# A change to a kernel

A Trainium2 kernel in raw Bass. Each change is traced through the code before it is run; then its result is given, and at the end why.

## The inputs

From the reference program:

~~~python
D_MODEL = 1024
BATCH = 1
SEQ = 256
DEPTH = 2
N_A_LAYERS = DEPTH // 2
N_B_LAYERS = DEPTH - N_A_LAYERS
N_DENSE_LAYERS = (DEPTH + 1) // 2
N_MOE_LAYERS = DEPTH // 2
N_META = 16
RG_BLOCK_WIDTH = 128
D_RNN = (4 * D_MODEL // 3) // RG_BLOCK_WIDTH * RG_BLOCK_WIDTH
N_RG_BLOCKS = D_RNN // RG_BLOCK_WIDTH
CONV_WIDTH = 4
RG_C = 8.0
N_HEADS = D_MODEL // 64
QK_NOPE = 64
QK_ROPE = 32
V_HEAD = 64
KV_LORA = D_MODEL // 4
Q_LORA = 3 * D_MODEL // 8
ROPE_THETA = 10000.0
Q_BLOCK = 128
D_FF = 3 * D_MODEL
N_EXPERTS = 8
TOP_K = 2
E_FF = 7 * D_MODEL // 2
RMS_EPS = 1e-6
kernel_name = "yoco_rglru_mla_moe_hybrid"
~~~

The reference program's inputs, by name, type and shape:

~~~text
x: float32 [1, 256, 1024]
meta_tokens: float32 [16, 1024]
a_pre_norm: float32 [1, 1024]
a_w_in: float32 [1, 1024, 2560]
a_conv_w: float32 [1, 4, 1280]
a_conv_b: float32 [1, 1280]
a_gate_a_w: float32 [1, 10, 128, 128]
a_gate_a_b: float32 [1, 1280]
a_gate_x_w: float32 [1, 10, 128, 128]
a_gate_x_b: float32 [1, 1280]
a_lambda: float32 [1, 1280]
a_w_out: float32 [1, 1280, 1024]
a_post_norm: float32 [1, 1024]
kv_norm: float32 [1024]
kv_w_dkv: float32 [1024, 288]
kv_latent_norm: float32 [256]
kv_w_ukv: float32 [256, 2048]
b_pre_norm: float32 [1, 1024]
b_w_dq: float32 [1, 1024, 384]
b_q_norm: float32 [1, 384]
b_w_uq: float32 [1, 384, 1536]
b_w_o: float32 [1, 1024, 1024]
b_post_norm: float32 [1, 1024]
f_pre_norm: float32 [1, 1024]
f_w_gate_up: float32 [1, 1024, 6144]
f_w_down: float32 [1, 3072, 1024]
f_post_norm: float32 [1, 1024]
m_pre_norm: float32 [1, 1024]
m_router_w: float32 [1, 1024, 8]
m_router_b: float32 [1, 8]
m_w_gate_up: float32 [1, 8, 1024, 7168]
m_w_down: float32 [1, 8, 3584, 1024]
m_post_norm: float32 [1, 1024]
~~~

## The kernel

This version passes the check below. Parts that the changes do not touch are left out, as marked.

~~~python
from contextlib import ExitStack
import numpy as np
import concourse.bass as bass
from concourse import mybir
ALU = mybir.AluOpType
ACT = mybir.ActivationFunctionType
F32 = mybir.dt.float32
F32R = mybir.dt.float32r
I32 = mybir.dt.int32
AX_X = mybir.AxisListType.X
P = 128
D = 1024
KD = D // P
META, SEQ = 16, 256
T = META + SEQ
TB = [(0, 128), (128, 128), (256, 16)]
# ... lines 17 to 21 left out
QK = NOPE + ROPE
# ... lines 23 to 26 left out
NE, TOPK = 8, 2
EF = 3584
NT = 512
# ... lines 30 to 33 left out
RAW, SPLIT = 6, 3
# ... lines 35 to 72 left out
    for half in range(2):
# ... lines 74 to 79 left out
    for half in range(2):
# ... lines 81 to 132 left out
def yoco_kernel(nc, w, params, consts, gain_rows, x_tok, out):
    with ExitStack() as ctx:
        def sb(name, shape, dt=F32, stack=None):
            return (stack or ctx).enter_context(nc.sbuf_tensor(name, shape, dt))
        def sem(name):
            return ctx.enter_context(nc.semaphore(name))
# ... lines 139 to 143 left out
        small = sb("small", [P, 256])
        banks = [ctx.enter_context(nc.psum_tensor(f"bank{i}", [P, 512], F32)) for i in range(8)]
        def pr(name, c=None):
            a, b = PARAM[name]
            return par[:, a:b] if c is None else par[:, a + c:a + c + 1]
# ... lines 149 to 151 left out
        ident, ones, eps = cn("ident"), cn("ones"), pr("eps")
# ... lines 153 to 160 left out
        with ExitStack() as ph:
            x_in = sb("x_in", [P, 3, D], stack=ph)
# ... lines 163 to 175 left out
        with ExitStack() as ph:
# ... lines 177 to 186 left out
            v_tok = sb("v_tok", [P, 3, D], stack=ph)
            qT = sb("qT", [QK, 4, T], stack=ph)
            rope_a = sb("rope_a", [P, T], stack=ph)
            pT = sb("pT", [P, 2, 432], stack=ph)
        s_sb = mix.rearrange("p k n -> p (k n)")[:, 0:3 * 656].rearrange("p (h n) -> p h n", h=3)
        body.close()
        k_temp, rope_b = qT[:, 0, :], cq[:, 0, :]
# ... lines 194 to 201 stand in the diff
        eh_lo = sb("eh_lo", [P, KE, P], F32R)
        e_silu = sb("e_silu", [P, NT])
        e_h = sb("e_h", [P, 2, NT])
        y_exp = sb("y_exp", [P, D])
        sel = sb("sel", [P, 3, P], F32R)
        selT = sb("selT", [P, 3, P])
        grow = sb("grow", [P, D])
        rbias = sb("rbias", [P, NE])
        gw = sb("gw", [P, KD, NE])
# ... lines 211 to 217 stand in the diff
        pe_done = sem("pe_done")
        emptied = {"A": sem("emptied_by_act"), "V": sem("emptied_by_dve")}
        dve_step = sem("dve_step")
        sq_ready, root_taken, norm_f32, act_hi, act_lo, res_scaled, res_done = (
            sem("sq_ready"), sem("root_taken"), sem("norm_f32"), sem("act_hi"), sem("act_lo"), sem("res_scaled"),
            sem("res_done"))
        conv_done, xc_hi_done, xc_lo_done = sem("conv_done"), sem("xc_hi_done"), sem("xc_lo_done")
        lam_abs, lam_exp = sem("lam_abs"), sem("lam_exp")
        loga_ready, a_ready, root_in, root_done, scan_done = (
            sem("loga_ready"), sem("a_ready"), sem("root_in"), sem("root_done"), sem("scan_done"))
        gated, gelu_done = sem("gated"), sem("gelu_done")
        z_f32, z_hi, z_lo = sem("z_f32"), sem("z_hi"), sem("z_lo")
        fhi_done, flo_done = sem("fhi_done"), sem("flo_done")
# ... lines 231 to 238 stand in the diff
            sem("sel_done"), sem("x_hi_done"), sem("x_lo_done"), sem("selT_done"), sem("gate_done"))
# ... lines 240 to 246 stand in the diff
            sem("fin_sum"), sem("fin_std"), sem("fin_done"), sem("out_written"))
        c8 = small[:, 0:RB]
        lt = [small[:, 16 * k + 16:16 * k + 16 + RB] for k in range(6)]
        smax, nbias, rsum, rcp = (small[:, 112 + 16 * k:112 + 16 * k + 9] for k in range(4))
        mss, mrs = small[:, 192:195], small[:, 208:211]
        def rows(a):
# ... lines 253 to 257 left out
        def source(name, j):
            return {
# ... lines 260 to 269 left out
                "ukv": lambda: w_ukv[:, :, D * j:D * j + D],
# ... lines 271 to 278 left out
        step = {}
        block = ctx.enter_context(nc.Block())
        @block.tensor
        def _(pe):
            count = [0]
            def mark(ins, *keys):
                ins.then_inc(pe_done, 1)
                count[0] += 1
                for key in keys:
                    step[key] = count[0]
            def bank_of(name, j):
# ... lines 290 to 292 left out
                return banks[n % BANKS]
# ... lines 294 to 426 left out
            for g in range(4):
                wc = chunk("uq", g)
                for i, (name, m) in enumerate((("qn", 2 * g), ("qn", 2 * g + 1), ("qro", g), ("qsw", g))):
                    columns_tile(name, m, wc, P * i, (cq_hi, cq_lo), KQ, P, *([("chunk", CH[("uq", g)])] if i == 3 else []))
                for h in range(4 * g, 4 * g + 4):
# ... lines 432 to 435 left out
                    for b, (t0, n) in enumerate(TB):
                        ps = bank_of("s", (h, b))
                        mark(nc.tensor.matmul(ps[0:n, 0:SC[b][1]], qT[:, h % 4, t0:t0 + n], kT[:, h, 0:SC[b][1]],
# ... lines 439 to 457 left out
            for half in range(2):
                pe.wait_ge(res_done, RES["bo"] + 4 * half + 4)
                for b, (t0, n) in enumerate(TB):
                    for c in range(4):
                        last = nc.tensor.transpose(banks[2 * b + half][0:n, P * c:P * c + P],
                                                   hT[:, 4 * half + c, t0:t0 + n], ident)
                    mark(last, ("h_tok", b, half))
            pe.wait_ge(gw_done, 1)
            for b, (t0, n) in enumerate(TB):
                for k in range(KD):
                    last = nc.tensor.matmul(banks[6][0:n, NE * b:NE * b + NE], hT[:, k, t0:t0 + n], gw[:, k, :],
                                            start=(k == 0), stop=(k == KD - 1))
            mark(last, "logits")
            pe.wait_ge(assigned, 1)
            a = rt[:, 0, :]
            for b in range(3):
                for bb in range(b + 1):
                    last = nc.tensor.matmul(banks[7][:, NE * b:NE * b + NE], cn("tri") if bb == b else ones,
                                            a[:, NE * bb:NE * bb + NE], start=(bb == 0), stop=(bb == b))
            for bb in range(3):
                last = nc.tensor.matmul(banks[7][:, 3 * NE:4 * NE], ones, a[:, NE * bb:NE * bb + NE],
# ... lines 479 to 495 stand in the diff
            def expert(it):
                def emark(ins, *keys):
                    mark(ins, *(("e",) + key for key in keys))
                def echunk(c):
                    pe.wait_ge(lo_done, it * EC + (NC0 + c + 1))
                    s = (NC0 + c) % SPLIT
                    k = 4 if c < 4 * UT else 2
                    return [x[s][:].rearrange("p (k n) -> p k n", k=k) for x in (w_hi, w_lo)]
                pe.wait_ge(x_hi_done, it + 1)
                pe.wait_ge(x_lo_done, it + 1)
                def turn(j):
# ... lines 507 to 522 stand in the diff
                            c = 4 * j + 2 * g + kh
                            wc = echunk(c)
                            for k in range(4):
                                kk = 4 * kh + k
# ... lines 527 to 536 stand in the diff
                                                    start=(b == 0), stop=(b == 2))
                        emark(last, ("gate",))
                    if d == 3:
                        turn(UT - 1)
                    if d == 5:
                        pe.wait_ge(eh_lo_done, (it + 1) * UT)
                        for b in range(3):
                            last = nc.tensor.transpose(banks[6][:, P * b:P * b + P], sel[:, b, :].bitcast(F32), ident)
                        emark(last, ("selT",))
# ... lines 546 to 552 stand in the diff
                            ff = 2 * d + f
# ... lines 554 to 573 stand in the diff
            at(eng, "tile", TN[(name, j)])
# ... lines 575 to 580 stand in the diff
        def slot_free_in_loop(eng, it, c):
            if c >= SPLIT:
                at_expert(eng, it, "chunk", c - SPLIT)
            else:
                eng.wait_ge(pe_done, it * step["per_expert"] + (step[("e", "chunk", EC + c - SPLIT)] - step["per_expert"]))
        @block.sync
        def _(sp):
            sp.dma_start(con[:], consts).then_inc(in_const, 16)
            for b, (t0, n) in enumerate(TB):
                sp.dma_start(x_in[0:n, b, :], x_tok[t0:t0 + n, :]).then_inc(in_x, 16)
            sp.dma_start(par[:], params).then_inc(in_par, 16)
            for n, (name, j, cols) in enumerate(PLAN):
                if n >= RAW:
                    sp.wait_ge(lo_done, n - RAW + 1)
                src = source(name, j)
                sp.dma_start(raw[n % RAW][:, 0:cols].rearrange("p (k n) -> p k n", k=src.shape[1]), src)\
                    .then_inc(landed[n % RAW], 16)
            def expert_loads(it, e, chunks=EC):
                up = w["m_w_gate_up"][0, bass.ds(e, 1)].rearrange("a (k p) n -> p (a k) n", p=P)
                dn = w["m_w_down"][0, bass.ds(e, 1)].rearrange("a (k p) n -> p (a k) n", p=P)
                for c in range(chunks):
                    slot = (NC0 + c) % RAW
                    sp.wait_ge(lo_done, it * EC + (NC0 + c - RAW + 1))
                    if c < 4 * UT:
                        j, g, kh = c // 4, c // 2 % 2, c % 2
                        src = up[:, 4 * kh:4 * kh + 4, EF * g + NT * j:EF * g + NT * j + NT]
                    else:
                        f = 2 * (c - 4 * UT)
                        src = dn[:, f:f + 2, :]
                    sp.dma_start(raw[slot][:].rearrange("p (k n) -> p k n", k=src.shape[1]), src)\
                        .then_inc(landed[slot], 16)
            with sp.Fori(0, NE) as e:
                expert_loads(e, e)
            sp.wait_ge(rounds_ready, 1)
            rounds = sp.value_load(rounds_i[0:1, 0:1], min_val=1, max_val=3)
            with sp.If(rounds > 1):
                with sp.Fori(1, rounds) as r:
# ... lines 618 to 626 stand in the diff
        def _(pool):
            pool.wait_ge(krope_done, 1)
            at(pool, "tile", TN[("cq", KQ - 1)])
# ... lines 630 to 652 stand in the diff
            def ahead(n):
                while issued[0] <= min(n, NC0 - 1):
                    c = issued[0]
                    name, j, cols = PLAN[c]
                    act.wait_ge(landed[c % RAW], 16 * (c // RAW + 1))
                    slot_free(act, c)
                    src, dst = raw[c % RAW][:, 0:cols], w_hi[c % SPLIT]
                    dst = dst[:, 0:cols] if name not in ("dkr", "uq") else dst[:, :]
                    for d, s in pieces(name, source(name, j).shape[1], src, dst):
                        last = nc.scalar.copy(d, s)
                    last.then_inc(hi_done, 1)
                    issued[0] += 1
            def empty(name, j, dst, func=ACT.Copy, rows=None, **kw):
# ... lines 666 to 668 left out
            def empty_squared(name, m, dst, square):
                ps = at_tile(act, name, m)
                nc.scalar.activation(dst, ps[:, 0:T], ACT.Copy)
                nc.scalar.activation(square, ps[:, 0:T], ACT.Square).then_inc(emptied["A"], 1)
            def squares(after, n):
                for k in range(KD):
                    act.wait_ge(after, n + k + 1)
                    nc.scalar.activation(sq[:, k, :], hT[:, k, :], ACT.Square).then_inc(sq_ready, 1)
            def root(name):
                i, kn = NORM[name], NORMS[NORM[name]][1]
                at(act, "sum", name)
                nc.scalar.activation(rstd[:, i % 2, :], banks[6 + i % 2][:, 0:T], ACT.Sqrt, bias=eps,
                                     scale=1.0 / (kn * P)).then_inc(root_taken, 1)
            def rounded(name, dst, src, kn):
                for k in range(kn):
                    act.wait_ge(norm_f32, NORMED[name] + k + 1)
                    nc.scalar.copy(dst[:, k, 0:T], src[:, k, :]).then_inc(act_hi, 1)
# ... lines 686 to 692 left out
            nc.scalar.activation(lt[2], lt[1], ACT.Exp, scale=-1.0).then_inc(lam_exp, 1)
            for j in range(RB // 2):
# ... lines 695 to 697 left out
                for m in range(2 * j - 2, 2 * j) if j else ():
                    act.wait_ge(conv_done, m + 1)
                    nc.scalar.copy(xc_hi[:, m, :], xc[:, m, :]).then_inc(xc_hi_done, 1)
            for m in (RB - 2, RB - 1):
                act.wait_ge(conv_done, m + 1)
                nc.scalar.copy(xc_hi[:, m, :], xc[:, m, :]).then_inc(xc_hi_done, 1)
# ... lines 704 to 711 left out
            for half in range(2):
# ... lines 713 to 720 left out
                nc.scalar.activation(th, th, ACT.Sqrt, scale=-1.0).then_inc(root_done, 1)
# ... lines 722 to 740 left out
            def f_round(m):
                act.wait_ge(emptied["V"], EMPTIED[TN[("f_u", m)]])
                nc.scalar.copy(hid_hi[:, m, :], f_h[:, m % 4, :]).then_inc(fhi_done, 1)
# ... lines 744 to 777 left out
            for half in range(2):
                ahead(CH[("ukv", half)] + 2)
                for m in range(4 * half, 4 * half + 4):
                    ps = at_tile(act, "kn", m)
                    nc.scalar.copy(kT[0:NOPE, 2 * m, :], ps[0:NOPE, 0:T])
                    nc.scalar.copy(kT[0:NOPE, 2 * m + 1, :], ps[NOPE:P, 0:T]).then_inc(emptied["A"], 1)
                for b, (t0, n) in enumerate(TB):
                    empty("v", (b, half), v_tok[0:n, b, 512 * half:512 * half + 512], rows=slice(0, n))
            for h in range(HEADS + LAG + 2):
                if h < HEADS:
                    if h % 4 == 0:
                        g = h // 4
                        ahead(CH[("uq", g)] + 2)
                        for m in (2 * g, 2 * g + 1):
                            ps = at_tile(act, "qn", m)
                            i = 2 * (m % 2)
                            nc.scalar.copy(qT[0:NOPE, i, :], ps[0:NOPE, 0:T])
                            nc.scalar.copy(qT[0:NOPE, i + 1, :], ps[NOPE:P, 0:T]).then_inc(emptied["A"], 1)
                    act.wait_ge(max_done, h + 1)
                    for b, (t0, n) in enumerate(TB):
                        c, kn = SC[b]
                        i = 3 * (h % 3) + b
                        last = nc.scalar.activation(s_sb[0:n, h % 3, c:c + kn], s_sb[0:n, h % 3, c:c + kn], ACT.Exp,
                                                    bias=nbias[0:n, i:i + 1], scale=QK ** -0.5,
                                                    accum_out=rsum[0:n, i:i + 1])
                    last.then_inc(exp_done, 1)
                if LAG <= h < HEADS + LAG:
                    t = h - LAG
                    ps = at_tile(act, "pt", t)
                    if t >= 2:
                        at(act, "tile", TN[("o", t - 2)])
                    nc.scalar.copy(pT[:, t % 2, 0:416], ps[:, 0:416])
                    nc.scalar.copy(pT[0:META, t % 2, 416:432], ps[0:META, 416:432]).then_inc(emptied["A"], 1)
# ... lines 811 to 814 left out
                if h >= LAG + 3 and h % 2:
                    k = (h - LAG - 3) // 2
                    act.wait_ge(emptied["A"], EMPTIED[TN[("o", 2 * k + 1)]])
                    nc.scalar.copy(u_hi[:, k, :], sq[:, k, :]).then_inc(act_hi, 1)
# ... lines 819 to 822 left out
            def split(it, c, free):
                slot = (NC0 + c) % RAW
                act.wait_ge(landed[slot], it * (16 * EC // RAW) + 16 * ((NC0 + c) // RAW + 1))
                free()
                nc.scalar.copy(w_hi[(NC0 + c) % SPLIT][:], raw[slot][:]).then_inc(hi_done, 1)
            root("bo")
            for c in range(2):
# ... lines 830 to 859 stand in the diff
            def expert(it):
                for c in range(EC):
                    split(it, c + 2, lambda: slot_free_in_loop(act, it, c + 2))
                    if c % 4 == 0 and 1 <= c // 4 <= UT:
                        j = c // 4 - 1
# ... lines 865 to 871 stand in the diff
                        nc.scalar.copy(eh_hi[:, 4 * j:4 * j + 4, :],
                                       banks[6][:, :].rearrange("p (f n) -> p f n", f=4)).then_inc(eh_hi_done, 1)
                    if c == 4 * UT + 6:
                        at_expert(act, it, "selT")
# ... lines 876 to 882 stand in the diff
                for n in range(2):
                    nc.scalar.activation(y_exp[:, NT * n:NT * n + NT], banks[4 + n][:, :], ACT.Copy,
                                         scale=cur[:, 6:7]).then_inc(y_done, 1)
# ... lines 886 to 895 stand in the diff
            act.wait_ge(fin_std, 1)
            nc.scalar.activation(mrs, mss, ACT.Sqrt, bias=eps, scale=1.0 / D).then_inc(fin_std, 1)
        @block.vector
        def _(dve):
            issued = [0]
            steps = [0]
            def link(ins):
                ins.then_inc(dve_step, 1)
                steps[0] += 1
                dve.wait_ge(dve_step, steps[0])
            def ahead(n):
                while issued[0] <= min(n, NC0 - 1):
# ... lines 908 to 912 left out
                    src, hi, lo = raw[c % RAW][:, 0:cols], w_hi[c % SPLIT][:], w_lo[c % SPLIT][:]
                    if not full:
                        hi, lo = hi[:, 0:cols], lo[:, 0:cols]
                    for (d, s), (h, _) in zip(pieces(name, k, src, lo), pieces(name, k, src, hi.bitcast(F32))):
                        last = nc.vector.tensor_tensor(d, s, h, ALU.subtract)
# ... lines 918 to 924 left out
            def scaled(dst, src, gain, k, r):
                return nc.vector.scalar_tensor_tensor(out=dst[:, k, :], in0=src[:, k, :], scalar=pr(gain, k),
                                                      in1=r, op0=ALU.mult, op1=ALU.mult)
            def normalise(parts, r):
                blocks = [(p, k) for p in parts for k in range(p[6])]
                for i in range(len(blocks) + 2):
                    if i < len(blocks):
                        (name, lo, hi, dst, src, gain, _), k = blocks[i]
                        scaled(dst, src, gain, k, r).then_inc(norm_f32, 1)
                    if i >= 2:
                        (name, lo, hi, dst, src, gain, _), k = blocks[i - 2]
                        dve.wait_ge(act_hi, PART[name] + k + 1)
                        nc.vector.tensor_tensor(lo[:, k, 0:T], dst[:, k, :], hi[:, k, 0:T].bitcast(F32),
                                                ALU.subtract).then_inc(act_lo, 1)
            def residual(name, gain):
                r = reciprocal_of_root(name)
                for k in range(KD + 1):
                    if k < KD:
                        scaled(mix, mix, gain, k, r).then_inc(res_scaled, 1)
                    if k:
                        dve.wait_ge(res_scaled, RES[name] + k)
                        nc.vector.tensor_tensor(hT[:, k - 1, :], hT[:, k - 1, :], mix[:, k - 1, :], ALU.add)\
# ... lines 947 to 957 left out
            nc.vector.tensor_tensor(lt[1], pr("lam"), lt[0], ALU.max).then_inc(lam_abs, 1)
# ... lines 959 to 976 left out
            def conv(m):
# ... lines 978 to 980 left out
                for k in range(1, CONV):
                    ins = nc.vector.scalar_tensor_tensor(out=xc[:, m, :], in0=xr_gy[:, m, k:k + T],
# ... lines 983 to 1002 left out
            for half in range(2):
                hs = slice(half * HB, half * HB + HB)
                dve.wait_ge(emptied["A"], EMPTIED[TN[("i", half * HB + HB - 1)]])
                nc.vector.tensor_tensor(r_la[:, hs, :], r_la[:, hs, :], c8[:, hs, None].to_broadcast([P, HB, T]),
                                        ALU.mult).then_inc(loga_ready, 1)
                nc.vector.tensor_tensor(ig[:, hs, :], ig[:, hs, :], xc[:, hs, :], ALU.mult).then_inc(gated, 1)
            for half in range(2):
# ... lines 1010 to 1014 left out
                nc.vector.scalar_tensor_tensor(out=th, in0=xc[:, hs, :], scalar=1.0, in1=th, op0=ALU.add,
                                               op1=ALU.mult).then_inc(root_in, 1)
# ... lines 1017 to 1026 left out
            for half in range(2):
                hs = slice(half * HB, half * HB + HB)
                dve.wait_ge(gelu_done, half + 1)
                nc.vector.tensor_tensor(xc[:, hs, :], xc[:, hs, :], xr_gy[:, hs, 0:T], ALU.mult).then_inc(z_f32, 1)
# ... lines 1031 to 1070 left out
            ins = nc.vector.tensor_tensor(k_temp[NOPE:QK, :], ps[0:ROPE, 0:T], cn("sin")[0:ROPE, :], ALU.mult)
# ... lines 1072 to 1082 left out
            nc.vector.memset(banks[6][:, 0:3 * NE], 0.0).then_inc(gw_done, 1)
            nc.vector.memset(cur[:], 0.0)
            dve.wait_ge(krope_copied, 1)
            for h in range(HEADS + LAG + 3):
                if h < HEADS:
                    if h % 4 == 0:
# ... lines 1089 to 1091 left out
                        nc.vector.tensor_tensor(rope_a[:, :], ps[:, 0:T], cn("cos"), ALU.mult)\
                            .then_inc(emptied["V"], 1)
                        ps = at_tile(dve, "qsw", g)
                        nc.vector.tensor_tensor(rope_b[:, :], ps[:, 0:T], cn("sin"), ALU.mult)\
                            .then_inc(emptied["V"], 1)
                        dve.wait_ge(emptied["V"], EMPTIED[TN[("qsw", g)]])
                        link(nc.vector.tensor_tensor(rope_a[:, :], rope_a[:, :], rope_b[:, :], ALU.add))
# ... lines 1099 to 1101 left out
                    if h >= 3:
                        at(dve, "tile", TN[("pt", h - 3)])
                    i = 3 * (h % 3)
                    for b, (t0, n) in enumerate(TB):
                        c, kn = SC[b]
                        ps = at_tile(dve, "s", (h, b))
                        nc.vector.tensor_tensor_reduce(s_sb[0:n, h % 3, c:c + kn], ps[0:n, 0:kn],
                                                       cn(f"mask{b}")[0:n, :], 1.0, -3.0e38, ALU.add, ALU.max,
                                                       smax[0:n, i + b:i + b + 1]).then_inc(emptied["V"], 1)
                    dve.wait_ge(emptied["V"], EMPTIED[TN[("s", (h, 2))]])
                    nc.vector.tensor_scalar(nbias[:, i:i + 3], smax[:, i:i + 3], -(QK ** -0.5), None, ALU.mult)\
                        .then_inc(max_done, 1)
                if 1 <= h < HEADS + 1:
# ... lines 1115 to 1118 left out
                    for b, (t0, n) in enumerate(TB):
                        c, kn = SC[b]
                        last = nc.vector.tensor_scalar(s_sb[0:n, t % 3, c:c + kn], s_sb[0:n, t % 3, c:c + kn],
                                                       rcp[0:n, i + b:i + b + 1], None, ALU.mult)
                    last.then_inc(prob_done, 1)
                if h >= LAG + 4 and h % 2 == 0:
                    k = (h - LAG - 4) // 2
                    dve.wait_ge(act_hi, PART["o"] + k + 1)
                    nc.vector.tensor_tensor(u_lo[:, k, :], sq[:, k, :], u_hi[:, k, :].bitcast(F32), ALU.subtract)\
# ... lines 1128 to 1131 left out
            def split(it, c):
                dve.wait_ge(hi_done, it * EC + (NC0 + c + 1))
                s = (NC0 + c) % SPLIT
                nc.vector.tensor_tensor(w_lo[s][:], raw[(NC0 + c) % RAW][:], w_hi[s][:].bitcast(F32), ALU.subtract)\
                    .then_inc(lo_done, 1)
            for c in range(2):
                split(0, c)
            a_, g_, lg, p_, o1, o2, pos, t_ = (rt[:, k, :] for k in range(8))
            cols = rt[:, 9, :]
            m1, i1, m2, i2, s_, t3, c_ = (cols[:, 3 * k:3 * k + 3] for k in range(7))
            def v3(x):
# ... lines 1143 to 1154 stand in the diff
            dve.wait_ge(logit_exp, 1)
            link(nc.vector.tensor_reduce(s_, v3(lg), AX_X, ALU.add))
            link(nc.vector.reciprocal(s_, s_))
            link(nc.vector.tensor_tensor(v3(p_), v3(lg), wide(s_), ALU.mult))
            for m_, i_, o_ in ((m1, i1, o1), (m2, i2, o2)):
                link(nc.vector.tensor_reduce(m_, v3(p_), AX_X, ALU.max))
                link(nc.vector.tensor_tensor(v3(t_), v3(p_), wide(m_), ALU.is_equal))
                link(nc.vector.scalar_tensor_tensor(out=t_, in0=t_, scalar=-float(NE), in1=cn("expert"),
                                                    op0=ALU.mult, op1=ALU.add))
                link(nc.vector.tensor_reduce(i_, v3(t_), AX_X, ALU.min))
                link(nc.vector.tensor_scalar(i_, i_, float(NE), None, ALU.add))
                link(nc.vector.tensor_tensor(v3(o_), v3(cn("expert")), wide(i_), ALU.is_equal))
                link(nc.vector.scalar_tensor_tensor(out=p_, in0=o_, scalar=-2.0, in1=p_, op0=ALU.mult, op1=ALU.add))
            link(nc.vector.tensor_tensor(t_, o1, o2, ALU.add))
            nc.vector.tensor_tensor(v3(a_), v3(t_), wide(cn("valid")), ALU.mult).then_inc(assigned, 1)
            link(nc.vector.tensor_tensor(s_, m1, m2, ALU.add))
            link(nc.vector.reciprocal(s_, s_))
            nc.vector.tensor_tensor(m1, m1, s_, ALU.mult)
            link(nc.vector.tensor_tensor(m2, m2, s_, ALU.mult))
            nc.vector.tensor_tensor(v3(o1), v3(o1), wide(m1), ALU.mult)
            link(nc.vector.tensor_tensor(v3(o2), v3(o2), wide(m2), ALU.mult))
            link(nc.vector.tensor_tensor(g_, o1, o2, ALU.add))
            at(dve, "positions")
            link(nc.vector.scalar_tensor_tensor(out=pos, in0=banks[7][:, 0:3 * NE], scalar=1.0, in1=a_,
                                                op0=ALU.add, op1=ALU.mult))
            link(nc.vector.tensor_scalar(pos, pos, -1.0, None, ALU.add))
            def choose(e, linked):
                for b in range(3):
                    nc.vector.tensor_scalar(cur[:, b:b + 1], v3(pos)[:, b, bass.ds(e, 1)], 0.0, None, ALU.add)
                for b in range(3):
                    ins = nc.vector.tensor_scalar(cur[:, 3 + b:4 + b], v3(g_)[:, b, bass.ds(e, 1)], 0.0, None, ALU.add)
                linked(ins)
                for b in range(3):
                    ins = nc.vector.tensor_scalar(sel[:, b, :], cn("iota"), cur[:, b:b + 1], None, ALU.is_equal)
                ins.then_inc(sel_done, 1)
                for b in range(3):
                    ins = nc.vector.tensor_scalar(v3(pos)[:, b, bass.ds(e, 1)], cur[:, b:b + 1], -float(P), None,
                                                  ALU.add)
                linked(ins)
            choose(0, link)
            link(nc.vector.tensor_reduce(c_[:, 0:1], banks[7][:, 3 * NE:4 * NE], AX_X, ALU.max))
            nc.vector.tensor_scalar(c_[:, 1:2], c_[:, 0:1], float(P), 1.0, ALU.is_gt, ALU.add)
# ... lines 1197 to 1208 stand in the diff
            LINKS = 2
            def expert(it, e):
                done = [0]
                def elink(ins):
                    ins.then_inc(loop_step, 1)
                    done[0] += 1
# ... lines 1215 to 1226 stand in the diff
                        dve.wait_ge(eh_hi_done, it * UT + (j + 1))
                        nc.vector.tensor_tensor(eh_lo[:, 4 * j:4 * j + 4, :],
                                                banks[6][:, :].rearrange("p (f n) -> p f n", f=4),
                                                eh_hi[:, 4 * j:4 * j + 4, :].bitcast(F32), ALU.subtract)\
                            .then_inc(eh_lo_done, 1)
                    if c == 4 * UT + 2:
                        at_expert(dve, it, "gate")
                        nc.vector.tensor_copy(cur[:, 6:7], banks[7][:, 0:1]).then_inc(gate_done, 1)
                    if c == 4 * UT + 6:
# ... lines 1236 to 1256 stand in the diff
            for b, (t0, n) in enumerate(TB):
                link(nc.vector.scalar_tensor_tensor(out=y_acc[0:n, b, :], in0=y_acc[0:n, b, :],
                                                    scalar=mrs[0:n, b:b + 1], in1=grow[0:n, :],
                                                    op0=ALU.mult, op1=ALU.mult))
                nc.vector.tensor_tensor(y_acc[0:n, b, :], y_acc[0:n, b, :], h_tok[0:n, b, :], ALU.add)\
                    .then_inc(fin_done, 1)
_WEIGHTS = ["a_w_in", "a_gate_a_w", "a_gate_x_w", "a_w_out", "kv_w_dkv", "kv_w_ukv", "b_w_dq", "b_w_uq", "b_w_o",
            "f_w_gate_up", "f_w_down", "m_w_gate_up", "m_w_down"]
_VECTORS = {"a_pre": "a_pre_norm", "conv_b": "a_conv_b", "ga_b": "a_gate_a_b", "gx_b": "a_gate_x_b",
            "lam": "a_lambda", "a_post": "a_post_norm", "kv_norm": "kv_norm", "latent": "kv_latent_norm",
            "b_pre": "b_pre_norm", "q_norm": "b_q_norm", "b_post": "b_post_norm", "f_pre": "f_pre_norm",
            "f_post": "f_post_norm", "m_pre": "m_pre_norm"}
def shape_constants():
# ... lines 1270 to 1276 left out
    put("valid", [[float(i < n) for _, n in TB] for i in range(P)])
    put("expert", np.tile(np.arange(NE) + NE, 3)[None, :])
    for b, (t0, n) in enumerate(TB):
        width = CONST[f"mask{b}"][1] - CONST[f"mask{b}"][0]
        put(f"mask{b}", np.where(np.arange(width)[None, :] <= t0 + np.arange(P)[:, None], 0.0, -1.0e30))
    half = ROPE // 2
# ... lines 1283 to 1289 left out
def kernel(**inputs):
# ... lines 1291 to 1299 left out
    put("router_w", x["m_router_w"][0].reshape(KD, P, NE).transpose(1, 0, 2).reshape(P, KD * NE))
    put("eps", EPS)
# ... lines 1302 to 1304 left out
    arrays["gain_rows"] = np.concatenate([x["m_pre_norm"].reshape(1, -1), x["m_post_norm"].reshape(1, -1),
# ... lines 1306 to 1313 left out
~~~

## The check

Each version is built for the chip and then run in the instruction-level simulator with its race detector on. The run must end, and the outputs must be finite and agree with the reference within bounds. A version can fail by a data race, a semaphore race, a deadlock, NaN or inf, wrong values, a read of memory that it has not written, or a refusal by the build. The simulator fills memory that was never written with NaN and refuses most reads of bytes that still belong to an earlier tile.

## Change 1, to the kernel above

~~~diff
--- before.py
+++ after.py
@@ -194,8 +194,8 @@
         SC = [(0, 128), (128, 256), (384, T)]
         eh_hi = sb("eh_hi", [P, KE, P], F32R)
         h_tok = sb("h_tok", [P, 3, D])
-        u_thi = sb("u_thi", [P, 3, D], F32R)
-        u_tlo = sb("u_tlo", [P, 3, D], F32R)
+        h_thi = sb("h_thi", [P, 3, D], F32R)
+        h_tlo = sb("h_tlo", [P, 3, D], F32R)
         y_acc = sb("y_acc", [P, 3, D])
         x_hi = sb("x_hi", [P, KD, P], F32R)
         x_lo = sb("x_lo", [P, KD, P], F32R)
@@ -211,7 +211,6 @@
         rt = sb("rt", [P, 10, 3 * NE])
         cur = sb("cur", [P, 8])
         rounds_i = sb("rounds_i", [1, 1], I32)
-        m_gain = e_h[:].rearrange("p a n -> p (a n)")
         landed = [sem(f"landed{i}") for i in range(RAW)]
         hi_done, lo_done = sem("hi_done"), sem("lo_done")
         in_const, in_par, in_x, in_rows = sem("in_const"), sem("in_par"), sem("in_x"), sem("in_rows")
@@ -231,8 +230,8 @@
         krope_done, krope_copied, qrope_done = sem("krope_done"), sem("krope_copied"), sem("qrope_done")
         max_done, exp_done, prob_done = sem("max_done"), sem("exp_done"), sem("prob_done")
         gw_done, hsum_done, rstd_t = sem("gw_done"), sem("hsum_done"), sem("h_std_done")
-        u_tok_done, logit_in, logit_exp, assigned = (
-            sem("u_tok_done"), sem("logit_in"), sem("logit_exp"), sem("assigned"))
+        h_lo_done, logit_in, logit_exp, assigned = (
+            sem("h_lo_done"), sem("logit_in"), sem("logit_exp"), sem("assigned"))
         rounds_ready = sem("rounds_ready")
         h_tok_done = sem("h_tok_done")
         sel_done, x_hi_done, x_lo_done, selT_done, gate_done = (
@@ -240,7 +239,7 @@
         silu_done, eh_done, eh_hi_done, eh_lo_done = (
             sem("silu_done"), sem("eh_done"), sem("eh_hi_done"), sem("eh_lo_done"))
         y_done, added = sem("y_done"), sem("added")
-        h_scaled, u_f32_done, u_hi_done = sem("h_scaled"), sem("u_f32_done"), sem("u_hi_done")
+        h_hi_done = sem("h_hi_done")
         pads_zeroed, mrs_done = sem("pads_zeroed"), sem("mrs_done")
         loop_step = sem("loop_step")
         fin_sum, fin_std, fin_done, out_written = (
@@ -479,17 +478,22 @@
                                         start=(bb == 0), stop=(bb == 2))
             mark(last, "positions")
             pe.wait_ge(h_tok_done, 6)
-            def gather(done):
-                for part, src in enumerate((u_thi, u_tlo)):
-                    for k in range(KD):
+            def gather():
+                for b in range(3):
+                    nc.tensor.matmul(banks[7][:, 1:2], sel[:, b, :].bitcast(F32), mrs[:, b:b + 1],
+                                     start=(b == 0), stop=(b == 2))
+                for k in range(KD):
+                    for part, src in enumerate((h_thi, h_tlo)):
                         for b in range(3):
-                            last = nc.tensor.matmul(banks[2 * part + k // 4][:, P * (k % 4):P * (k % 4) + P],
+                            last = nc.tensor.matmul(banks[k // 4][:, P * (k % 4):P * (k % 4) + P],
                                                     src[:, b, P * k:P * k + P], sel[:, b, :],
-                                                    start=(b == 0), stop=(b == 2))
-                    done(last, part)
-            pe.wait_ge(u_tok_done, 3)
+                                                    start=(part == 0 and b == 0), stop=(part == 1 and b == 2))
+                return last
+            def scatter(bank, b, n):
+                return nc.tensor.matmul(bank[:, :], selT[:, b, :], y_exp[:, NT * n:NT * n + NT], start=True, stop=True)
+            pe.wait_ge(h_lo_done, 3)
             pe.wait_ge(sel_done, 1)
-            gather(lambda last, part: mark(last, ("first_x", part)))
+            mark(gather(), "first_x")
             pe.wait_ge(rounds_ready, 1)
             rounds = pe.value_load(rounds_i[0:1, 0:1], min_val=1, max_val=3)
             base = step["loop"] = count[0]
@@ -507,16 +511,12 @@
                     pe.wait_ge(eh_done, it * UT + (j + 1))
                     if j:
                         pe.wait_ge(eh_lo_done, it * UT + j)
-                    else:
-                        pe.wait_ge(added, it * 6 + 1)
                     for f in range(4):
                         last = nc.tensor.transpose(banks[6][:, P * f:P * f + P], e_h[:, j % 2, P * f:P * f + P], ident)
                     emark(last, ("turned", j))
                 for j in range(UT):
                     if j >= 2:
                         pe.wait_ge(eh_done, it * UT + (j - 1))
-                    if j == 1:
-                        pe.wait_ge(added, it * 6 + 1)
                     for g in range(2):
                         ps = banks[2 * (j % 2) + g]
                         for kh in range(2):
@@ -527,10 +527,18 @@
                                 last = product(ps[:, :], (x_hi[:, kk, :], x_lo[:, kk, :]), [x[:, k, :] for x in wc],
                                                kk == 0, kk == KD - 1)
                             emark(last, ("chunk", c), *([("up", j)] if g and kh else []))
+                            if c < 6:
+                                pe.wait_ge(selT_done, it + 1)
+                                pe.wait_ge(y_done, it * 2 + (2 if c >= 2 else 1))
+                                if c >= 3:
+                                    pe.wait_ge(added, it * 6 + (c - 1))
+                                emark(scatter(banks[(7, 4, 5)[c % 3]], c % 3, c // 3), ("scattered", c))
                     if j:
                         turn(j - 1)
                 for d in range(KE // 2):
                     wc = echunk(4 * UT + d)
+                    if d == 0:
+                        pe.wait_ge(added, it * 6 + 7)
                     if d == 1:
                         for b in range(3):
                             last = nc.tensor.matmul(banks[7][:, 0:1], sel[:, b, :].bitcast(F32), cur[:, 3 + b:4 + b],
@@ -546,7 +554,7 @@
                     if d == 9:
                         pe.wait_ge(sel_done, it + 2)
                         pe.wait_ge(eh_done, (it + 1) * UT)
-                        gather(lambda last, part: emark(last, ("x", part)))
+                        emark(gather(), ("x",))
                     pe.wait_ge(eh_lo_done, it * UT + ((2 * d + 1) // 4 + 1))
                     for n in range(2):
                         for f in range(2):
@@ -554,20 +562,16 @@
                             last = product(banks[4 + n][:, :], (eh_hi[:, ff, :], eh_lo[:, ff, :]),
                                            [x[:, f, NT * n:NT * n + NT] for x in wc], ff == 0, ff == KE - 1)
                     emark(last, ("chunk", 4 * UT + d))
-                pe.wait_ge(selT_done, it + 1)
-                for n in range(2):
-                    pe.wait_ge(y_done, it * 2 + (n + 1))
-                    if n == 0:
-                        pe.wait_ge(x_lo_done, it + 2)
-                    for b in range(3):
-                        i = 3 * n + b
-                        last = nc.tensor.matmul(banks[(6, 7, 2, 3, 4, 5)[i]][:, :], selT[:, b, :],
-                                                y_exp[:, NT * n:NT * n + NT], start=True, stop=True)
-                        emark(last, ("scattered", i))
             with pe.Fori(0, rounds) as r:
                 with pe.Fori(0, NE) as e:
                     expert(r * NE + e)
             step["per_expert"] = count[0] - base
+            last_it = rounds * NE
+            pe.wait_ge(selT_done, last_it + 1)
+            pe.wait_ge(y_done, last_it * 2 + 2)
+            pe.wait_ge(x_lo_done, last_it + 1)
+            for i in range(6):
+                mark(scatter(banks[(7, 6, 5, 4, 3, 2)[i]], i // 2, i % 2), ("last_scattered", i))
         def at(eng, *key):
             eng.wait_ge(pe_done, step[key if len(key) > 1 else key[0]])
         def at_tile(eng, name, j):
@@ -575,6 +579,8 @@
             return banks[TN[(name, j)] % BANKS]
         def at_expert(eng, it, *key):
             eng.wait_ge(pe_done, it * step["per_expert"] + step[("e",) + key])
+        def at_last(eng, rounds, i):
+            eng.wait_ge(pe_done, rounds * (NE * step["per_expert"]) + (step[("last_scattered", i)] - step["per_expert"]))
         def slot_free(eng, n):
             if n >= SPLIT:
                 at(eng, "chunk", n - SPLIT)
@@ -618,9 +624,11 @@
                     with sp.Fori(0, NE) as e:
                         expert_loads(r * NE + e, e)
             expert_loads(rounds * NE, 0, 2)
+            sp.wait_ge(fin_done, 1)
+            sp.dma_start(out[0:P - META, :], y_acc[META:P, 0, :]).then_inc(out_written, 16)
+            sp.wait_ge(fin_done, 2)
+            sp.dma_start(out[P - META:2 * P - META, :], y_acc[:, 1, :]).then_inc(out_written, 16)
             sp.wait_ge(fin_done, 3)
-            sp.dma_start(out[0:P - META, :], y_acc[META:P, 0, :]).then_inc(out_written, 16)
-            sp.dma_start(out[P - META:2 * P - META, :], y_acc[:, 1, :]).then_inc(out_written, 16)
             sp.dma_start(out[2 * P - META:SEQ, :], y_acc[0:META, 2, :]).then_inc(out_written, 16)
             sp.wait_ge(out_written, 48)
         @block.gpsimd
@@ -630,23 +638,18 @@
             nc.gpsimd.tensor_copy(kT[NOPE:QK, :, :], rope_a[NOPE:QK, None, :].to_broadcast([ROPE, HEADS, T]))\
                 .then_inc(krope_copied, 1)
             pool.wait_ge(res_done, RES["bo"] + 1)
-            pool.dma_start(m_gain, gain_rows[0:1, 0:D].to_broadcast([P, D])).then_inc(in_rows, 16)
             pool.dma_start(grow[:], gain_rows[0:1, D:2 * D].to_broadcast([P, D])).then_inc(in_rows, 16)
             pool.dma_start(rbias[:], gain_rows[0:1, 2 * D:2 * D + NE].to_broadcast([P, NE])).then_inc(in_rows, 16)
+            nc.gpsimd.memset(selT[:], 0.0).then_inc(selT_done, 1)
+            nc.gpsimd.memset(y_exp[:], 0.0).then_inc(y_done, 2)
             pool.wait_ge(res_done, RES["bo"] + KD)
-            nc.gpsimd.memset(u_thi[:, 2, :].bitcast(F32), 0.0)
-            nc.gpsimd.memset(u_tlo[:, 2, :].bitcast(F32), 0.0).then_inc(pads_zeroed, 1)
-            pool.wait_ge(in_rows, 48)
+            nc.gpsimd.memset(h_thi[:, 2, :].bitcast(F32), 0.0)
+            nc.gpsimd.memset(h_tlo[:, 2, :].bitcast(F32), 0.0).then_inc(pads_zeroed, 1)
+            nc.gpsimd.memset(y_acc[:], 0.0).then_inc(added, 1)
             for b, (t0, n) in enumerate(TB):
-                pool.wait_ge(h_scaled, b + 1)
-                nc.gpsimd.tensor_tensor(y_acc[0:n, b, :], y_acc[0:n, b, :], m_gain[0:n, :], ALU.mult)\
-                    .then_inc(u_f32_done, 1)
-            for b, (t0, n) in enumerate(TB):
-                pool.wait_ge(u_hi_done, b + 1)
-                nc.gpsimd.tensor_tensor(u_tlo[0:n, b, :], y_acc[0:n, b, :], u_thi[0:n, b, :].bitcast(F32),
-                                        ALU.subtract).then_inc(u_tok_done, 1)
-            pool.wait_ge(u_tok_done, 3)
-            nc.gpsimd.memset(y_acc[:], 0.0).then_inc(added, 1)
+                pool.wait_ge(h_hi_done, b + 1)
+                nc.gpsimd.tensor_tensor(h_tlo[0:n, b, :], h_tok[0:n, b, :], h_thi[0:n, b, :].bitcast(F32),
+                                        ALU.subtract).then_inc(h_lo_done, 1)
         @block.scalar
         def _(act):
             issued = [0]
@@ -830,30 +833,25 @@
                 split(0, c, lambda: slot_free(act, NC0 + c))
             for half in range(2):
                 for b, (t0, n) in enumerate(TB):
-                    at(act, "h_tok", b, half)
-                    nc.scalar.copy(h_tok[0:n, b, 512 * half:512 * half + 512], banks[2 * b + half][0:n, :])\
-                        .then_inc(h_tok_done, 1)
-            act.wait_ge(h_tok_done, 6)
+                    i, c = 3 * half + b, 512 * half
+                    act.wait_ge(h_tok_done, i + 1)
+                    nc.scalar.activation(e_h[0:n, half, :], h_tok[0:n, b, c:c + 512], ACT.Square,
+                                         accum_out=small[0:n, 220 + 2 * b + half:221 + 2 * b + half])\
+                        .then_inc(hsum_done, 1)
+                    act.wait_ge(hsum_done, i + 1)
+            act.wait_ge(hsum_done, 7)
+            nc.scalar.activation(mrs, mss, ACT.Sqrt, bias=eps, scale=1.0 / D).then_inc(rstd_t, 1)
+            act.wait_ge(pads_zeroed, 1)
             for b, (t0, n) in enumerate(TB):
-                nc.scalar.activation(y_acc[0:n, b, :], h_tok[0:n, b, :], ACT.Square,
-                                     accum_out=mss[0:n, b:b + 1]).then_inc(hsum_done, 1)
-            act.wait_ge(hsum_done, 3)
-            nc.scalar.activation(mrs, mss, ACT.Sqrt, bias=eps, scale=1.0 / D).then_inc(rstd_t, 1)
-            act.wait_ge(mrs_done, 1)
-            for b, (t0, n) in enumerate(TB):
-                nc.scalar.activation(y_acc[0:n, b, :], h_tok[0:n, b, :], ACT.Copy, scale=mrs[0:n, b:b + 1])\
-                    .then_inc(h_scaled, 1)
+                nc.scalar.copy(h_thi[0:n, b, :], h_tok[0:n, b, :]).then_inc(h_hi_done, 1)
             act.wait_ge(logit_in, 1)
             nc.scalar.activation(rt[:, 2, :], rt[:, 2, :], ACT.Exp).then_inc(logit_exp, 1)
-            act.wait_ge(pads_zeroed, 1)
-            for b, (t0, n) in enumerate(TB):
-                act.wait_ge(u_f32_done, b + 1)
-                nc.scalar.copy(u_thi[0:n, b, :], y_acc[0:n, b, :]).then_inc(u_hi_done, 1)
             def take_x():
-                xf = x_hi[:].rearrange("p k n -> p (k n)")
-                nc.scalar.copy(xf[:, 0:512], banks[0][:, :])
-                nc.scalar.copy(xf[:, 512:1024], banks[1][:, :]).then_inc(x_hi_done, 1)
-            at(act, "first_x", 0)
+                for k in range(KD):
+                    last = nc.scalar.activation(x_hi[:, k, :], banks[k // 4][:, P * (k % 4):P * (k % 4) + P], ACT.Copy,
+                                                scale=pr("m_pre", k))
+                last.then_inc(x_hi_done, 1)
+            at(act, "first_x")
             take_x()
             act.wait_ge(rounds_ready, 1)
             rounds = act.value_load(rounds_i[0:1, 0:1], min_val=1, max_val=3)
@@ -865,7 +863,8 @@
                         at_expert(act, it, "up", j)
                         if j:
                             act.wait_ge(eh_done, it * UT + j)
-                        nc.scalar.activation(e_silu[:], banks[2 * (j % 2)][:, :], ACT.Silu).then_inc(silu_done, 1)
+                        nc.scalar.activation(e_silu[:], banks[2 * (j % 2)][:, :], ACT.Silu,
+                                             scale=cur[:, 7:8]).then_inc(silu_done, 1)
                     if c % 4 == 0 and 2 <= c // 4 <= UT + 1:
                         j = c // 4 - 2
                         at_expert(act, it, "turned", j)
@@ -876,7 +875,7 @@
                         nc.scalar.copy(selT[:], banks[6][:, 0:3 * P].rearrange("p (b n) -> p b n", b=3))\
                             .then_inc(selT_done, 1)
                     if c == 4 * UT + 10:
-                        at_expert(act, it, "x", 0)
+                        at_expert(act, it, "x")
                         take_x()
                 at_expert(act, it, "chunk", EC - 1)
                 act.wait_ge(gate_done, it + 1)
@@ -886,10 +885,10 @@
             with act.Fori(0, rounds) as r:
                 with act.Fori(0, NE) as e:
                     expert(r * NE + e)
-            act.wait_ge(added, rounds * (NE * 6) + 1)
             for b, (t0, n) in enumerate(TB):
                 for half in range(2):
                     i = 2 * b + half
+                    act.wait_ge(added, rounds * (NE * 6) + (i + 2))
                     nc.scalar.activation(e_h[0:n, half, :], y_acc[0:n, b, 512 * half:512 * half + 512],
                                          ACT.Square, accum_out=small[0:n, 220 + i:221 + i]).then_inc(fin_sum, 1)
                     act.wait_ge(fin_sum, i + 1)
@@ -1143,12 +1142,20 @@
                 return x.rearrange("p (b e) -> p b e", b=3)
             def wide(x):
                 return x[:, :, None].to_broadcast([P, 3, NE])
+            for half in range(2):
+                for b, (t0, n) in enumerate(TB):
+                    at(dve, "h_tok", b, half)
+                    nc.vector.tensor_copy(h_tok[0:n, b, 512 * half:512 * half + 512], banks[2 * b + half][0:n, :])\
+                        .then_inc(h_tok_done, 1)
+            halves = small[:, 220:226].rearrange("p (b h) -> p b h", h=2)
+            dve.wait_ge(hsum_done, 6)
+            nc.vector.tensor_reduce(mss, halves, AX_X, ALU.add).then_inc(hsum_done, 1)
             dve.wait_ge(rstd_t, 1)
             nc.vector.reciprocal(mrs, mrs).then_inc(mrs_done, 1)
             dve.wait_ge(mrs_done, 1)
             at(dve, "logits")
             link(nc.vector.tensor_tensor(v3(lg), v3(banks[6][:, 0:3 * NE]), wide(mrs), ALU.mult))
-            dve.wait_ge(in_rows, 48)
+            dve.wait_ge(in_rows, 32)
             link(nc.vector.tensor_tensor(v3(lg), v3(lg), rbias[:, None, :].to_broadcast([P, 3, NE]), ALU.add))
             link(nc.vector.tensor_reduce(m1, v3(lg), AX_X, ALU.max))
             nc.vector.tensor_tensor(v3(lg), v3(lg), wide(m1), ALU.subtract).then_inc(logit_in, 1)
@@ -1197,12 +1204,16 @@
             link(nc.vector.tensor_scalar(c_[:, 2:3], c_[:, 0:1], 2.0 * P, None, ALU.is_gt))
             link(nc.vector.tensor_tensor(c_[:, 1:2], c_[:, 1:2], c_[:, 2:3], ALU.add))
             nc.vector.tensor_copy(rounds_i[0:1, 0:1], c_[0:1, 1:2]).then_inc(rounds_ready, 1)
-            def take_x():
-                xf = x_lo[:].rearrange("p k n -> p (k n)")
-                nc.vector.tensor_copy(xf[:, 0:512], banks[2][:, :])
-                nc.vector.tensor_copy(xf[:, 512:1024], banks[3][:, :]).then_inc(x_lo_done, 1)
-            at(dve, "first_x", 1)
-            take_x()
+            def take_x(n):
+                dve.wait_ge(x_hi_done, n)
+                nc.vector.tensor_copy(cur[:, 7:8], banks[7][:, 1:2])
+                for k in range(KD):
+                    last = nc.vector.scalar_tensor_tensor(
+                        out=x_lo[:, k, :], in0=banks[k // 4][:, P * (k % 4):P * (k % 4) + P], scalar=pr("m_pre", k),
+                        in1=x_hi[:, k, :].bitcast(F32), op0=ALU.mult, op1=ALU.subtract)
+                last.then_inc(x_lo_done, 1)
+            at(dve, "first_x")
+            take_x(1)
             dve.wait_ge(added, 1)
             dve.wait_ge(rounds_ready, 1)
             rounds = dve.value_load(rounds_i[0:1, 0:1], min_val=1, max_val=3)
@@ -1215,12 +1226,18 @@
                     dve.wait_ge(loop_step, it * LINKS + done[0])
                 for c in range(EC):
                     split(it, c + 2)
+                    if 2 <= c < 8:
+                        i = c - 2
+                        at_expert(dve, it, "scattered", i)
+                        y = y_acc[:, i % 3, NT * (i // 3):NT * (i // 3) + NT]
+                        nc.vector.tensor_tensor(y, y, banks[(7, 4, 5)[i % 3]][:, :], ALU.add).then_inc(added, 1)
                     if c % 4 == 0 and 1 <= c // 4 <= UT:
                         j = c // 4 - 1
                         dve.wait_ge(silu_done, it * UT + (j + 1))
                         if j >= 2:
                             at_expert(dve, it, "turned", j - 2)
-                        nc.vector.tensor_tensor(e_h[:, j % 2, :], banks[2 * (j % 2) + 1][:, :], e_silu[:], ALU.mult)\
+                        nc.vector.scalar_tensor_tensor(out=e_h[:, j % 2, :], in0=banks[2 * (j % 2) + 1][:, :],
+                                                       scalar=cur[:, 7:8], in1=e_silu[:], op0=ALU.mult, op1=ALU.mult)\
                             .then_inc(eh_done, 1)
                     if c % 4 == 0 and 2 <= c // 4 <= UT + 1:
                         j = c // 4 - 2
@@ -1236,21 +1253,17 @@
                         at_expert(dve, it, "selT")
                         choose((e + 1) % NE, elink)
                     if c == 4 * UT + 10:
-                        at_expert(dve, it, "x", 1)
-                        take_x()
-                for n in range(2):
-                    for b in range(3):
-                        i = 3 * n + b
-                        at_expert(dve, it, "scattered", i)
-                        y = y_acc[:, b, NT * n:NT * n + NT]
-                        nc.vector.tensor_tensor(y, y, banks[(6, 7, 2, 3, 4, 5)[i]][:, :], ALU.add)\
-                            .then_inc(added, 1)
+                        at_expert(dve, it, "x")
+                        take_x(it + 2)
                 assert done[0] == LINKS
             with dve.Fori(0, rounds) as r:
                 with dve.Fori(0, NE) as e:
                     expert(r * NE + e, e)
+            for i in range(6):
+                at_last(dve, rounds, i)
+                y = y_acc[:, i // 2, NT * (i % 2):NT * (i % 2) + NT]
+                nc.vector.tensor_tensor(y, y, banks[(7, 6, 5, 4, 3, 2)[i]][:, :], ALU.add).then_inc(added, 1)
             dve.wait_ge(fin_sum, 6)
-            halves = small[:, 220:226].rearrange("p (b h) -> p b h", h=2)
             nc.vector.tensor_reduce(mss, halves, AX_X, ALU.add).then_inc(fin_std, 1)
             dve.wait_ge(fin_std, 2)
             link(nc.vector.reciprocal(mrs, mrs))
~~~

### Trace

1. Hunks in order.
- 194, 211, 231, 240: `u_thi/u_tlo` become `h_thi/h_tlo` with the same shapes. `m_gain`, `h_scaled` and `u_f32_done` go. New names are `h_lo_done` and `h_hi_done`.
- 479 (PE): `gather` sums hi and lo into banks 0 and 1 and adds a matmul of `mrs` into `banks[7][:, 1:2]`. `scatter` is new.
- 507, 527, 546, 554 (PE): the `added` waits in `turn(0)` and `j == 1` go. Six scatters move to chunks c<6, into banks (7,4,5). `d == 0` waits on `added`. Six last scatters follow the loop.
- 575: `at_last`. 618 (SP): stores wait on `fin_done` 1, 2, 3.
- 630 (Pool): two row DMAs. Memsets of `selT` (+1 `selT_done`), `y_exp` (+2 `y_done`) and `y_acc` (+1 `added`). `h_tlo` is computed here.
- 830 to 886 (ACT): squares go into `small[:, 220:226]`, `h_thi` is copied, `take_x` scales by `m_pre`, Silu takes `scale=cur[:, 7:8]`, the final waits are per i.
- 1143 to 1236 (DVE): `h_tok` copies, reduce into `mss`, `in_rows` 32, `take_x(n)`, adds in the loop and after it.

2. Counters.
- `in_rows`: two DMAs give 32, matching `dve.wait_ge(in_rows, 32)`.
- `hsum_done`: ACT gives 1 to 6 and waits for each, DVE waits for 6 and makes 7, ACT waits for 7 before the Sqrt.
- `h_tok_done` i+1 follows DVE's order (half, then b), which is ACT's `i = 3 * half + b`.

3. Is `small[:, 220:226]` written on all partitions before the new reduce? For b=2, `accum_out=small[0:n, 224+half]` covers 16 partitions, while `tensor_reduce(mss, halves, ...)` reads 128. The earlier code read `mss`, written only on `[0:n]`, over all 128 partitions in the Sqrt, and `halves` likewise at the end. That passes only if `small` is initialised at columns 194 and 224:226 before those reads. The initialising line is left out. If it is a zero fill, the pad rows give `mrs = 1/sqrt(eps)`, finite, and `sel` is zero there because `valid` makes `pos = -1`. No fault shows in the printed lines.

4. `h_thi`, `h_tlo`, `y_acc`. ACT waits on `pads_zeroed` 1 before copying `h_thi[0:n, b]`, and it has waited on `h_tok_done` up to 6. Pool waits on `h_hi_done` b+1. PE waits on `h_lo_done` 3. The `y_acc` memset now follows `res_done >= RES["bo"] + KD`, as do the `h_thi` memsets. Whether `y_acc` overlays freed buffers still in use depends on omitted allocations, but every residual step has finished by then.

5. First gather. It reads `mrs` and `sel` after `sel_done` 1, which DVE raises after `dve.wait_ge(mrs_done, 1)`. Its `start=True` matmul writes bank 7, column 1. Who else touches bank 7 at that time? DVE's sequence is:
- `choose(0, link)`, in which `ins.then_inc(sel_done, 1)` sits in the middle;
- then `link(nc.vector.tensor_reduce(c_[:, 0:1], banks[7][:, 3 * NE:4 * NE], AX_X, ALU.max))`.

PE waits only on `h_tok_done` 6, `h_lo_done` 3 and `sel_done` 1, then issues `matmul(banks[7][:, 1:2], ...)` on 128 partitions. The wait `pe.wait_ge(rounds_ready, 1)`, which would cover the reduce, stands after `mark(gather(), "first_x")`.

6. Does any chain order the two? `h_lo_done` comes from Pool, after `h_hi_done` from ACT, after `rstd_t` and `pads_zeroed`. None of these follows DVE's reduce. In the other direction DVE waits on `at(dve, "first_x")` only after the reduce. So the PE write to bank 7 column 1 and the DVE read of bank 7 columns 24:32 are unordered. The earlier gather wrote banks 0 to 3 only, so the pair is new. The Trainium skill, "PSUM — Partial Sum Buffer", states that two engines on one bank and quadrant collide even at disjoint columns, and that guarding must go by bank. This is a PSUM bank conflict, and both are released within a few instructions of `sel_done`. The `pos` read of `banks[7][:, 0:24]`, which overlaps column 1, is linked before `choose` and is ordered.

7. Scatters in the loop, iteration 0. `selT_done >= 1` and `y_done >= 1` or 2 come from the Pool memsets, so zeros are scattered. Scatter 0 writes bank 7 after `x_lo_done >= it+1`, and that increment sits on a later DVE instruction than the `cur[:, 7:8]` copy of bank 7. For c=3, `added >= 6·it + 2` means add 0 is done, freeing bank 7; c=4 needs +3 (bank 4), c=5 needs +4 (bank 5). Iteration 1, c=1 writes bank 4 after `y_done >= 3`, ACT's first read of iteration 0; c=2 writes bank 5 after 4. For c<2 the scatter reads `y_exp` half 0 only. These close.

8. Is `y_done` ambiguous? Pool adds 2 at once and PE waits for 1 in iteration 0. Only that increment can meet it, since ACT's first increment follows chunk EC-1. ACT's rewrite of `y_exp` follows the same mark, which comes after all scatters.

9. Deadlock check. PE at c=3 waits for add 0, which DVE does at its c=2 after `split(it, 4)`. With SPLIT=3, chunk 4 needs the mark of chunk 1, already issued. PE c=4 needs add 1 after split 5 (chunk 2), and c=5 needs add 2 after split 6 (chunk 3). `d == 0` needs `6·it + 7`, done at DVE c=7. No cycle forms.

10. `turn(0)` lost its `added` wait. Bank 6 was last read by ACT's `selT` copy, and `selT_done >= it+1` at c=0 covers the previous iteration. In iteration 0 the logits read precedes `sel_done`. At `d == 9` the `mrs` matmul writes bank 7 after `sel_done >= it+2`, which follows the gate copy at `4*UT+2` on DVE.

11. `cur[:, 7:8]`. ACT's Silu waits for "up", which follows `x_lo_done`. DVE overwrites the column after "x", which follows `eh_done >= (it+1)*UT`, so the Silus are done. DVE reads banks 0 and 1 after `x_hi_done` n, so ACT and DVE do not overlap there. The new `scalar_tensor_tensor` ops have one PSUM tensor input each.

12. Tail. `at_last` gives rounds·8·per_expert plus base plus i+1, matching PE's count. The scatters wait on `selT_done` last+1, `y_done` 2·last+2 and `x_lo_done` last+1, which free banks 7, 6, 5 and 4. ACT's `added` wait 48·rounds+i+2 is the i-th last add, in the same (b, half) order.

13. Values. Up-projection of `h·m_pre`, then `mrs` on both the Silu input and the linear factor, equals the earlier normalised input. Empty slots get scale 0.

14. Weighing. Counters, loop ordering and values close. The open fault is step 6: bank 7 is written by PE and read by DVE with no semaphore between them, on every schedule, before the expert loop starts. The columns are disjoint, so the report depends on the conflict being tracked by bank, which the check lists. Step 3 is a lesser, unseen risk. The forecast is a data race as a PSUM bank conflict.

Verdict before the run: it fails with a data race (chance of passing: 33 in 100).

### Result

The version failed with a data race.

~~~text
PsumBankConflict: PSUM bank conflict (core 0): DVE READ(bank7) and the earlier PE WRITE(bank7) both use PSUM bank 7, partitions 0-31, and nothing orders them: the earlier instruction is PE instruction #3401 and engine DVE is only synchronized with PE instructions through #3398.
Prior Instruction I-3915 :  PE Matmult out=[dt.float32@bank7_set+1:[[512, 128], [1, 1]]] in=[dt.float32@small_set+210:[[256, 128], [1, 1]], dt.float32@sel_set+256:[[384, 128], [1, 128]]] start_tensor_calc=False stop_tensor_calc=True tile_size=(128, 128) tile_position=(0, 0) 
Current Instruction I-8248 : DVE TensorReduce wait:S[dve_step]>=113 out=[dt.float32@rt_set+234:[[240, 128], [1, 1]]] in=[dt.float32@bank7_set+24:[[512, 128], [1, 8]]] op=AluOpType.max axis=AxisListType.X  update:S[dve_step]++1
  F
~~~

## Trying a fix

Step 6 of the trace found this fault: PE #3401, the matmul from `small` column 210 into bank 7 column 1, is unordered with DVE's `tensor_reduce` of bank 7 columns 24 to 31. PE must wait for `rounds_ready`, which DVE raises after that reduce, before the first `gather()`.

~~~diff
--- before.py
+++ after.py
@@ -494,6 +494,6 @@
             pe.wait_ge(h_lo_done, 3)
             pe.wait_ge(sel_done, 1)
+            pe.wait_ge(rounds_ready, 1)
             mark(gather(), "first_x")
-            pe.wait_ge(rounds_ready, 1)
             rounds = pe.value_load(rounds_i[0:1, 0:1], min_val=1, max_val=3)
             base = step["loop"] = count[0]
~~~

DVE reads bank 7 with the reduce, links it, and raises `rounds_ready` before it waits for "first_x", so the moved wait orders the read first and closes no cycle. No count changes. In the loop, `sel_done` of `it + 2` already follows the gate copy from bank 7. The risk left is a hidden second fault, above all Pool's early memsets of `y_exp` and `y_acc` over storage whose earlier users are left out. Chance of passing: 75 in 100.

The patched version passed the check.

The run confirms that `pe.wait_ge(rounds_ready, 1)` before `mark(gather(), "first_x")` ends the conflict and closes no cycle; it was not run on a chip. The patch cures the fault and keeps the change. It gives up the overlap of the first gather with the rest of `choose(0, link)`, the reduce and the round count. "PE must wait" is too strong: the reduce could instead stand before `choose(0, link)`, ahead of `sel_done`. The forecast's doubt about Pool's memsets rested on left-out allocations.

## Why change 1 failed

The Trainium skill, "PSUM — Partial Sum Buffer", gives the rule: two engines on one bank and quadrant collide even at disjoint columns. Before the change the first gather wrote banks 0 to 3, and PE's next write to bank 7 came after its `rounds_ready` wait. On a chip, overlapping accesses raise `PSUM_COLLISION` and can corrupt the read that sets `rounds`; whether they overlap there was not run.

The trace in hindsight. The forecast was right, and steps 5 and 6 decided it. One clause of step 14 is unsupported: it says that the check lists a conflict tracked by bank, but the check names only a data race. Step 6 also overstates the skill page where it says that guarding must go by bank: the rule is by bank and 32-partition quadrant, and by bank is its simpler form. Here both accesses cover all 128 partitions, so the conclusion stands. The message settles the doubt whether disjoint columns of one bank are reported. Steps 3 and 4 rested on left-out lines (the initialisation of `small`, the allocations that `y_acc` might overlay). The patched version keeps that code unchanged and passed, so neither hid a second fault in the simulator check.

To carry over. When a change adds a matmul into a spare column of a PSUM bank, list every other engine's access to that bank and check that each one that shares a 32-partition quadrant with the new write is ordered against it by semaphores. A read placed after the increment that releases PE is unordered unless another semaphore orders it, and in a shared quadrant the pair conflicts even at disjoint columns.
